# A change to a kernel

A Trainium2 kernel in raw Bass. Each change is traced through the code before it is run; then its result is given, and at the end why.

## The inputs

From the reference program:

~~~python
D_MODEL = 1024
BATCH = 1
SEQ = 512
DEPTH = 1
MLA_HEADS = 8
MLA_NOPE = 64
MLA_ROPE = 32
MLA_V = 64
MLA_Q_LORA = 512
MLA_KV_LORA = 256
DIL_HEADS = 8
DIL_HEAD_DIM = 64
DIL_PATTERNS = ((128, 1), (512, 4), (2048, 16))
DIL_WIDTH = DIL_HEADS * DIL_HEAD_DIM
MIX_WIDTH = MLA_HEADS * MLA_V + DIL_WIDTH
IN_COLS = MLA_Q_LORA + MLA_KV_LORA + MLA_ROPE + 3 * DIL_WIDTH
SPLITS = (MLA_Q_LORA,
          MLA_Q_LORA + MLA_KV_LORA,
          MLA_Q_LORA + MLA_KV_LORA + MLA_ROPE,
          MLA_Q_LORA + MLA_KV_LORA + MLA_ROPE + DIL_WIDTH,
          MLA_Q_LORA + MLA_KV_LORA + MLA_ROPE + 2 * DIL_WIDTH)
D_FF = 2816
CONV_WIDTH = 3
ROPE_THETA = 10000.0
EPS = 1e-6
Q_BLOCK = 128
NEG_INF = -1e30
N_META = 16
SSM_WIDTH = 1024
SSM_GROUP = 16
SSM_GROUPS = SSM_WIDTH // SSM_GROUP
SSM_STATE = 64
DT_MIN = 1e-3
DT_MAX = 1e-1
HGRN_WIDTH = 1024
HGRN_HEAD_DIM = 128
HGRN_HEADS = HGRN_WIDTH // HGRN_HEAD_DIM
HGRN_CHUNK = 16
_drawn_inputs = setup_inputs
def setup_inputs(seed=0):
    out = dict(first_inputs(seed))
    for name, value in second_inputs(seed + 1).items():
        if name != "x":
            out[name + "_2"] = value
    return out
def setup_inputs(seed=0):
    import zlib
    import numpy as np
    out = dict(_drawn_inputs(seed))
    spreads = {}
    factors = {'g_mix_norm': 8.0,
     'g_q_lat': 8.0,
     'g_kv_lat': 8.0,
     'g_mla_q_nope': 8.0,
     'g_mla_q_pe': 8.0,
     'g_mla_k_nope': 8.0,
     'g_mla_k_pe': 8.0,
     'g_dil_q': 8.0,
     'g_dil_k': 8.0,
     'g_ffn_norm': 2.914,
     'b_conv': 7.138,
     'mix_norm_g_2': 3.794,
     'ssm_lambda_re_2': 64.0,
     'ssm_lambda_im_2': 26.2,
     'ssm_log_dt_2': 27.784,
     'ssm_b_re_2': 36.216,
     'ssm_b_im_2': 36.768,
     'ssm_c_re_2': 37.024,
     'ssm_c_im_2': 36.824,
     'hgrn_norm_g_2': 26.353,
     'ffn_norm_g_2': 12.32,
     'conv_b_2': 25.539,
     'final_norm_g_2': 8.117}
    for name, (base, spread) in spreads.items():
        noise = np.random.default_rng([zlib.crc32(name.encode()), seed]).standard_normal(out[name].shape)
        drawn = base * np.exp(spread * noise) if base else spread * noise
        out[name] = __import__('jax').numpy.asarray(drawn.astype(out[name].dtype))
    for name, factor in factors.items():
        out[name] = (out[name] * factor).astype(out[name].dtype)
    return out
~~~

## The kernel

This version passes the check below. Parts that the changes do not touch are left out, as marked.

~~~python
from contextlib import ExitStack
import numpy as np
import concourse.bass as bass
from concourse import mybir
ALU = mybir.AluOpType
ACT = mybir.ActivationFunctionType
F32 = mybir.dt.float32
F32R = mybir.dt.float32r
I32 = mybir.dt.int32
P = 128
D = 1024
KD = D // P
META = 16
SEQ = 512
T1, T2 = SEQ, META + SEQ
HT2 = T2 // 2
QB = SEQ // P
# ... lines 18 to 27 left out
HEADS = 8
HD = 64
RD = 32
# ... lines 31 to 38 left out
RING = 2
# ... lines 40 to 101 left out
class Plan:
# ... lines 103 to 121 left out
    def ahead(self, job):
        if job == 0:
            return []
        lo, hi = self.full[job - 2] if job > 1 else 0, self.full[job - 1]
# ... lines 126 to 134 left out
def make_plan():
# ... lines 136 to 145 left out
    p.shared("mv", 1, QB, 2)
    p.shared("dv", 4, QB)
# ... lines 148 to 170 left out
def emit(nc, A, out):
# ... lines 172 to 174 left out
    with ctx:
        def sem(name):
            return ctx.enter_context(nc.semaphore(name))
        base = -(-nc.sbuf_base // 64) * 64
        end = nc.sbuf_usable_end
        def at(name, shape, off, dt=F32):
            n = 4 * int(np.prod(shape[1:]))
            assert base + off + n <= end, (name, base + off + n - end)
            return nc.alloc_sbuf_tensor_at(name, shape, dt, offset=base + off)
# ... lines 184 to 189 left out
        small = at("small", [P, 64], o + 2400)
# ... lines 191 to 199 left out
        NZU = 3
        ZUO = o
        zu = at("zu", [P, NZU, T2], o)
        o += 4 * NZU * T2
# ... lines 204 to 207 left out
        rs = at("rs", [P, T2], o)
# ... lines 209 to 217 left out
        xrow = at("xrow", [P, QB, D], FREE)
        adab = [at(f"adab{i}", [P, 4, 256], FREE + 16384 + 4096 * i) for i in range(NADA)]
        Vm = at("Vm", [P, QB, 512], FREE + 38912)
        Vd = at("Vd", [P, QB, 512], FREE + 38912 + 8192)
        sqg = [at("sqg0", [P, NLN, T1], FREE + 38912 + 8192), at("sqg1", [P, NLN, T1], FREE + 38912)]
        prow = at("prow", [P, NBLK, P], ZREG)
        metar = at("metar", [META, D], ZREG + 8192)
        crows = at("crows", [KD, P], ZREG + 6144)
        xsq = at("xsq", [P, D], ZREG + 16384)
        diag = at("diag", [P, QB, P], ZREG + 20480)
        LAT = FREE + 38912 + 16384
# ... lines 229 to 232 left out
        TAB = LAT + 24576
        tab = at("tab", [P, 4, T1], TAB)
        acol = [at(f"acol{i}", [P, 256], TAB + 8192 + 1024 * i) for i in range(4)]
        posi = at("posi", [P, T1], TAB + 12288, I32)
        posf = at("posf", [P, T1], TAB + 14336)
        angt = at("angt", [P, 2, T1], TAB + 8192)
# ... lines 239 to 244 stand in the diff
        cv = at("cv", [P, 2, 2, T2], FREE + 67584 + 4256)
        R8 = 4 * KD * T2
# ... lines 247 to 293 left out
        Vt = at("Vt", [P, TB2, D], MD)
# ... lines 295 to 309 left out
        orow = at("orow", [P, QB, D], ZREG)
        gfin = at("gfin", [P, D], ZREG + 16384)
        sq3 = at("sq3", [P, 3, T1], FREE + 80384)
        ps = ctx.enter_context(nc.psum_tensor("ps", [P, 8, 512], F32))
# ... lines 314 to 319 left out
        def halves(T):
            return [(0, 0, T)] if T <= 512 else [(0, 0, HT2), (1, HT2, T)]
        def acc(n, T):
            s = 2 * (n % 2)
            return ps[:, s, 0:T] if T <= 512 else ps[:, s:s + 2, 0:HT2]
# ... lines 325 to 329 left out
            return ap if T <= 512 else ap.rearrange("p (a b) -> p a b", a=2)
        s_par2 = sem("s_par2")
# ... lines 332 to 338 stand in the diff
        marks = sem("marks")
        emptied = [sem(f"emptied{i}") for i in range(2)]
        ada_done, mod_mm, conv_mid = sem("ada_done"), sem("mod_mm"), sem("conv_mid")
        prow_t = sem("prow_t")
        xt_mm, xt_done = sem("xt_mm"), sem("xt_done")
        sq_done, stat_mm, rs_done = sem("sq_done"), sem("stat_mm"), sem("rs_done")
        zu_done, zhi_done, zlo_done = sem("zu_done"), sem("zhi_done"), sem("zlo_done")
# ... lines 346 to 384 left out
                                                           sem("ors_done"), sem("on_done"))
        og_done, ybhi_done, yblo_done, yahi_done, yalo_done = (
# ... lines 387 to 393 stand in the diff
                self.eng, self.sm, self.n, self.add = eng, sm, 0, None
            def __call__(self, ins):
# ... lines 396 to 403 left out
        def plus(n, i, step):
            return n if i is None else i * step + n
        def wait_emptied(eng, n, i=None, step=4):
            if n >= 2:
                eng.wait_ge(emptied[n % 2], plus(n // 2, i, step // 2))
        def wait_job_out(eng, n, i=None, step=4):
            eng.wait_ge(emptied[n % 2], plus(n // 2 + 1, i, step // 2))
        def spill_no(name, j):
            return KD * SPILLED.index(name) + j
# ... lines 413 to 420 left out
        NORMS = [
            dict(src=lambda k: tok(xT, k, T1), K=8, T=T1, gain=lambda k: gsc[:, 0, k:k + 1],
                 shift=lambda k: mod[:, k:k + 1], hi=lambda k: zhi[:, k, 0:T1], lo=lambda k: zlo[:, k, 0:T1]),
            dict(src=lat_src, K=4, T=T1, gain=lambda k: col("g_ql", k), shift=None,
                 hi=lambda k: lhi[:, k, :], lo=lambda k: llo[:, k, :]),
            dict(src=lambda k: lat_src(4 + k), K=2, T=T1, gain=lambda k: col("g_kvl", k), shift=None,
                 hi=lambda k: lhi[:, 4 + k, :], lo=lambda k: llo[:, 4 + k, :]),
            dict(src=lambda k: tok(xT, k, T1), K=8, T=T1, gain=lambda k: gsc[:, 1, k:k + 1],
                 shift=lambda k: mod[:, 24 + k:25 + k], hi=lambda k: zhi[:, k, 0:T1], lo=lambda k: zlo[:, k, 0:T1]),
            dict(src=lambda k: xT[:, k, :], K=8, T=T2, gain=lambda k: col("g_mix2", k), shift=None,
                 hi=lambda k: zhi[:, k, :], lo=lambda k: zlo[:, k, :]),
            dict(src=lambda k: xT[:, k, :], K=8, T=T2, gain=lambda k: col("g_ffn2", k), shift=None,
                 hi=lambda k: zhi[:, k, :], lo=lambda k: zlo[:, k, :]),
        ]
        nbase = [0]
        for s in NORMS:
            nbase.append(nbase[-1] + s["K"] * (2 if len(nbase) > 3 else 1))
        sbase = [max(b - KD, 0) for b in nbase]
        def half(n, h):
            w = (T1 if n in (3, 6) else T2) // 2
            return slice(h * w, h * w + w)
        def job_half(n, h):
            return slice(0, HT2 - META) if n == 4 and h == 0 else slice(HT2 - META, T1) if n == 4 else half(n, h)
# ... lines 444 to 449 stand in the diff
            T = T1 if n == 6 else T2
            return zu[:, 2, 0:T] if i == 0 else sq[:, i - 1, 0:T]
        SQ0, ADD0, RS0, STAT0 = ({n: b + (n - 3) * m for n in range(3, 7)} for b, m in ((6, 9), (0, 6), (3, 2), (6, 2)))
        RES = {3: "wo", 4: "b1down2", 5: "out", 6: "b2down2"}
        GROUPS = [
            dict(tiles=[0, 1, 2, 3], gain=["gdq"] * 4, ones="b64", w=64, rot=True),
            dict(tiles=[4, 5, 6, 7], gain=["gdk"] * 4, ones="b64", w=64, rot=True),
            dict(tiles=[16, 17, 18], gain=["gqp", "gqp", "gkp"], ones="b32", w=32, rot=True),
            dict(tiles=[12, 13, 14, 15], gain=["gkn"] * 4, ones="b64", w=64, rot=False),
            dict(tiles=[8, 9, 10, 11], gain=["gqn"] * 4, ones="b64", w=64, rot=False),
# ... lines 460 to 469 left out
        J, U = plan.job0, plan.unit0
        SCAN_STEPS = NC5 - 2
# ... lines 472 to 477 stand in the diff
            c = base + 2 * (t % 4) + r
            return small[:, c:c + 1]
# ... lines 480 to 490 left out
        w_ada, w_in, w_qb, w_kvb, w_o = (kpn(A[n][0]) for n in ("w_ada", "w_in", "w_q_b", "w_kv_b", "w_o"))
# ... lines 492 to 527 left out
        def stage_free(eng, n, i=None, step=4):
            if n < NST:
                return
            eng.wait_ge(split_done, plus(plan.loads[n - NST][1] + 1, i, step))
# ... lines 532 to 554 left out
        def ffn_loads(eng, f):
            up, down = kpn(A[f["up"]][0]), kpn(A[f["down"]][0])
            for kind, c, n in FFN_ORDER:
                n0 = plan.w_load[U[f["key"] + kind + str(c)]]
                if f["g2"] is None and (kind, c) == ("down", 2):
                    eng.wait_ge(marks, plan.full[J[f["key"] + "up2"] + 11])
                    eng.dma_start(gfin[:, :], A["final_norm_g_2"].rearrange("(a d) -> a d", a=1).to_broadcast([P, D]))\
# ... lines 562 to 571 left out
        def _(sp):
            sp.dma_start(cst[:, 0:3 * P], A["consts"][:, 0:3 * P]).then_inc(s_cst, 16)
            for t in range(QB):
                sp.dma_start(xrow[:, t, :], A["x"][0, t * P:(t + 1) * P, :]).then_inc(s_xin, 16)
            def ada_block(u):
                r, kind, half = u // 4, u // 2 % 2, u % 2
# ... lines 578 to 582 left out
                sp.dma_start(adab[u % NADA][:, :, :], w_ada[:, 4 * half:4 * half + 4, c0:c0 + 256]).then_inc(bulk_in[u % 8], 16)
# ... lines 584 to 673 left out
            for t in range(QB):
# ... lines 675 to 679 left out
            sp.wait_ge(s_out, 16 * QB)
        @block.scalar
        def _(act):
            link = Chain(act, a_link)
            def split_hi(u, i=None, step=4):
                slot, value = plan.landed[plan.w_load[u]]
                act.wait_ge(landed[slot], plus(value, i, 16 * step // NST))
                if u >= NHL:
                    act.wait_ge(marks, plus(plan.free[u - NHL], i, step))
                act.activation(whi[u % NHL][:], stage[slot][:], ACT.Copy).then_inc(hi_done, 1)
            def square_tile(n, j):
                wait_job_out(act, J[RES[n]] + j)
                if j >= 3:
                    act.wait_ge(acc_done, ADD0[n] + j - 2)
                T = T1 if n in (3, 6) else T2
                act.activation(square(n, 1 + j % 2 if j else 0), tok(xT, j, T), ACT.Square).then_inc(sq_done, 1)
            def square_last(n, h):
                if h == 0:
                    act.wait_ge(acc_done, ADD0[n] + 5)
                    act.wait_ge(res_half, n - 2)
# ... lines 700 to 726 stand in the diff
            for name, src, k in PARAMS:
                flat = A[src].rearrange("a b c -> (a b c)" if len(A[src].shape) == 3 else
# ... lines 729 to 735 left out
            act.wait_ge(prow_t, 1)
            act.activation(csil[:, :], ps[:, 2, 0:KD], ACT.Silu).then_inc(act_setup, 1)
            act.wait_ge(pads, 1)
            act.wait_ge(s_xin, 16 * QB)
            for t in range(QB):
                link(act.activation(xsq[:, :], xrow[:, t, :], ACT.Square, accum_out=small[:, 48 + t:49 + t]))
            link(act.activation(small[:, 52:56], small[:, 48:52], ACT.Ln, scale=1.0 / D, bias=small[:, 0:1]))
# ... lines 743 to 749 stand in the diff
                for u in plan.ahead(J[name] + j):
                    split_hi(u)
            def z_high(n, k):
                s, b = NORMS[n], nbase[n]
                act.wait_ge(zu_done, b + k + 1)
                act.activation(s["hi"](k), zu[:, (b + k) % NZU, 0:s["T"]], ACT.Identity,
                               bias=s["shift"](k) if s["shift"] else 0.0).then_inc(zhi_done, 1)
# ... lines 757 to 761 left out
            def raw(name, j, split=True):
# ... lines 763 to 768 left out
                if name[0:2] == "qn" and j == 0:
                    act.wait_ge(ada_done, KD - 1 if name == "qn01" else KD)
                if i == 0:
                    if g in (0, 1):
                        act.wait_ge(stat_mm, sbase[g + 2])
                    elif g >= 2:
# ... lines 775 to 778 left out
                else:
                    gain = GROUPS[g]["gain"][i]
                    act.activation(HT[:, t, :], src, ACT.Identity, scale=col(gain), bias=0.0).then_inc(emptied[job % 2], 1)
            def lat_scale(n):
                s = NORMS[n]
                act.wait_ge(stat_mm, sbase[n + 1])
                act.wait_ge(zu_done, nbase[n])
                link(act.activation(rs[:, 0:T1], ps[:, 3 + n, :], ACT.Ln, scale=1.0 / (s["K"] * P), bias=small[:, 0:1]))
                act.activation(rs[:, 0:T1], rs[:, 0:T1], ACT.Exp, scale=-0.5).then_inc(rs_done, 1)
            def group_log(g):
# ... lines 789 to 791 left out
                act.activation(sqg[g % 2][:, 0:n, :], ps[:, 4:4 + n, :], ACT.Ln, scale=1.0 / s["w"], bias=small[:, 0:1])\
                    .then_inc(gln_done, 1)
            def group_exp(g):
                n = len(GROUPS[g]["tiles"])
                act.wait_ge(gln_done, g + 1)
                act.activation(sqg[g % 2][:, 0:n, :], sqg[g % 2][:, 0:n, :], ACT.Exp, scale=-0.5).then_inc(grs_done, 1)
# ... lines 798 to 856 left out
            for t in range(NS + 5):
# ... lines 858 to 870 left out
                if t >= 7 and t % QB == 3:
                    m = (t - 7) // QB
                    act.wait_ge(at_o, QB * m + QB)
# ... lines 874 to 879 left out
            def ffn(b):
                f = FFNS[b]
                T, key = f["T"], f["key"]
                for kind, c, n in FFN_ORDER:
# ... lines 884 to 887 left out
                    if b == 0 and kind == "down" and c:
                        for j in range(8):
# ... lines 890 to 896 left out
                            if c == 2 and j in (3, 5, 7):
                                into_columns(j // 2 - 1)
# ... lines 899 to 911 left out
            def up_job(f, c, job0, pair0, i, j):
# ... lines 913 to 920 left out
                if j % 2:
# ... lines 922 to 927 left out
                    elif f["key"] != "b1":
# ... lines 929 to 941 left out
            def into_columns(b):
                act.wait_ge(xe_t, b + 1)
                if b >= 4:
                    act.wait_ge(e_mm, b - 3)
                act.activation(WE[b % 4][:, :, :, :].rearrange("p q c k -> p (q c k)").rearrange("p (b k) -> p b k", b=2),
                               ps[:, 6:8, :], ACT.Copy).then_inc(we_done, 1)
            ffn(0)
            norm(4)
            def u_job(j):
# ... lines 951 to 954 left out
                for b in range(2):
                    ins = act.activation(uD[j % 4][:, :, b * NC5 // 2:(b + 1) * NC5 // 2],
                                         ps[:, 2 * (n % 2) + b, 0:HT2].rearrange("p (c j) -> p j c", j=LC), ACT.Copy)
# ... lines 958 to 973 left out
            def k_evac(b):
                act.wait_ge(k_mm, b + 1)
                if b >= 2:
                    act.wait_ge(tt_in[b % 2], 16 * LC * (b // 2))
                act.activation(K16[b % 2][:, :, :].rearrange("p (q r) k -> p r q k", r=2),
# ... lines 979 to 989 stand in the diff
                    into_columns(7)
                spilled("q", j, ACT.Copy)
# ... lines 992 to 1010 left out
            def gate_log(h):
                act.wait_ge(hgate_in[h // 2], 16)
                act.activation(LF[:, h, :], KH[:, h, :], ACT.Ln, scale=gsc[:, 3, h:h + 1],
                               bias=gsc[:, 2, h:h + 1]).then_inc(lf_done, 1)
            def gate_exps(h):
# ... lines 1016 to 1020 left out
                act.activation(LF[:, h, :], LF[:, h, :], ACT.Exp, scale=-1.0).then_inc(em_done, 1)
# ... lines 1022 to 1032 left out
            for h in range(TB2, HEADS):
# ... lines 1034 to 1045 left out
            for h in range(HEADS):
# ... lines 1047 to 1061 left out
            heads_out(HEADS - 1)
# ... lines 1063 to 1067 left out
            act.wait_ge(o_mm, HEADS)
            for j in range(8):
                ahead("glu", j)
                if j % 2:
                    for h in (j - 1, j):
                        act.wait_ge(ostat_mm, h + 1)
                        act.activation(wide(KH[:, h, :], T2), ps[:, 4 + 2 * (h % 2):6 + 2 * (h % 2), 0:HT2], ACT.Ln,
                                       scale=1.0 / P, bias=small[:, 0:1]).then_inc(oln_done, 1)
# ... lines 1076 to 1083 left out
            act.wait_ge(oln_done, HEADS)
            for j in range(8):
                ahead("sp", j)
                if j == 0:
                    for h in range(HEADS):
                        act.activation(KH[:, h, :], KH[:, h, :], ACT.Exp, scale=-0.5).then_inc(ors_done, 1)
# ... lines 1090 to 1110 left out
            for h in range(2):
# ... lines 1112 to 1114 left out
                act.activation(r, r, ACT.Exp, scale=-0.5).then_inc(rs_done, 1)
# ... lines 1116 to 1122 left out
        def _(pe):
# ... lines 1124 to 1146 left out
            pe.transpose(ps[:, 2, 0:KD], crows[:, :], const("ident", KD, KD)).then_inc(prow_t, 1)
            pe.wait_ge(s_xin, 16 * QB)
            for k in range(KD):
                if k >= 2:
                    pe.wait_ge(xt_done, k - 1)
                for t in range(QB):
# ... lines 1153 to 1159 left out
            mm.then_inc(prow_t, 1)
# ... lines 1161 to 1164 left out
            mm.then_inc(prow_t, 1)
            def last_job(n, x_hi, x_lo, ks, between=None, behind=None):
# ... lines 1167 to 1170 left out
                for h in range(2):
# ... lines 1172 to 1179 left out
                    mm.then_inc(marks if h else half_mm, 1)
# ... lines 1181 to 1185 left out
            def half_stats(n, h):
                def parts(q, i):
                    if n < 6:
                        return [(ps[:, 4 + q, 0:half(n, q).stop // (q + 1)], const("ones"), square(n, i)[:, half(n, q)])]
                    return [(ps[:, 4 + q, t:t + 1], square(n, i)[:, (2 * q + t) * P:(2 * q + t + 1) * P], const("ones", n=1))
                            for t in range(2)]
                pe.wait_ge(acc_done, ADD0[n] + 6)
# ... lines 1193 to 1205 left out
            def first_pair(n, name):
# ... lines 1207 to 1211 left out
                for h in range(2):
                    c = half(n, h)
                    for k in range(KD):
                        pe.wait_ge(zlo_done, nbase[n] + KD * h + k + 1)
# ... lines 1216 to 1223 left out
            def block_sums(r):
                if r in (1, 2):
                    pe.wait_ge(xt_done, KD)
                if r == 3:
                    pe.wait_ge(dve_setup, 3)
# ... lines 1229 to 1239 left out
            def first_products(k):
                pe.wait_ge(zlo_done, k + 1)
# ... lines 1242 to 1248 left out
                        mm.then_inc(marks, 1)
            block_sums(0)
# ... lines 1251 to 1257 stand in the diff
                if k in (1, 3):
                    block_sums(2 + k // 2)
            def ada_sums(g):
                pe.wait_ge(ada_done, KD * (g - 1))
                if g > 2:
                    pe.wait_ge(mod_read, g - 2)
                else:
                    pe.wait_ge(gsin_done, len(ROTS))
                for k in range(KD):
                    mm = pe.matmul(ps[:, 3 if g < 4 else 7, k:k + 1], asum[g][:, k * P:(k + 1) * P], const("ones", n=1), start=True, stop=True)
                mm.then_inc(mod_mm, 1)
# ... lines 1269 to 1299 left out
            def group_rot(g, p):
# ... lines 1301 to 1306 left out
                if (g, p) != (0, 0):
                    pe.wait_ge(gsin_done, ROTS.index((g, p)))
# ... lines 1309 to 1336 left out
            pe.wait_ge(zlo_done, nbase[3])
# ... lines 1338 to 1355 left out
            ada_sums(2)
            tokens_out("mv", 1, QB, *kvl, 2, 2, at={1: 4})
            tokens_out("dv", 4, QB, zx(zhi), zx(zlo), KD, 2)
            ada_sums(3)
# ... lines 1360 to 1387 left out
            def values(q):
                kind, hp, i = STEPS[q]
                V = Vm if kind == "mla" else Vd
                m = q // QB
# ... lines 1392 to 1405 left out
            for t in range(NS + 4):
                if t < NS:
# ... lines 1408 to 1410 left out
                if 3 <= t < NS + 3:
                    turn(t - 3)
# ... lines 1413 to 1419 stand in the diff
                T = f["T"]
                for kind, c, n in FFN_ORDER:
# ... lines 1422 to 1424 left out
                    if b == 0 and kind == "down" and c:
                        if c == 1:
                            ssm_turn()
                        for j in range(8 if c == 1 else 7):
                            gemm(name, j, zx(ghi[c % 2]), zx(glo[c % 2]), T, ks=CH[c])
                            if c == 2 and j in (2, 4, 6):
                                turn_xe(j // 2 - 1)
# ... lines 1432 to 1434 left out
                    if b == 1 and kind == "down":
                        hi, lo = real(ghi[c % 2]), real(glo[c % 2])
                        for j in range(8 if c < 2 else 7):
                            gemm(name, j, hi, lo, T1, ks=CH[c])
# ... lines 1439 to 1444 left out
                    if (kind, c) == ("up", 0):
                        first_pair(5 if b else 3, name)
                        if b == 0:
                            ada_sums(5)
# ... lines 1449 to 1462 left out
            def turn_out(j):
# ... lines 1464 to 1466 left out
                for t in range(QB):
# ... lines 1468 to 1470 left out
            def turn_last(h):
                if h == 0:
                    pe.wait_ge(res_half, 4)
# ... lines 1474 to 1490 left out
            def turn_xe(b):
                pe.wait_ge(xe_re, b + 1)
                pe.wait_ge(xe_done, b + 1)
                if b:
                    pe.wait_ge(we_done, b)
                else:
                    pe.wait_ge(s5_bb, 1)
                for q in range(BP):
                    for c in range(2):
                        k = 2 * q + c
                        mm = pe.transpose(ps[:, 6 + k // 4, (k % 4) * P:(k % 4 + 1) * P], XE[b % 2][:, q, c, :],
                                          const("ident"))
                mm.then_inc(xe_t, 1)
            def chunk_ends(b):
# ... lines 1505 to 1513 left out
                                           WE[b % 4][:, q, c, r * SP:(r + 1) * SP], U5[:, 2 * (BP * b + q) + r, :],
                                           start=True, stop=True)
# ... lines 1516 to 1524 stand in the diff
                    turn_xe(j)
# ... lines 1526 to 1619 left out
            def head_deltas(h, b):
                if b == 0:
                    pe.wait_ge(ko_done, h + 1)
                elif NB64 * h + 2 * b > 2:
# ... lines 1624 to 1628 left out
            def head_values(h):
                pe.wait_ge(sT_done, 3 * min(h + 2, HEADS))
# ... lines 1631 to 1649 left out
            for h in range(HEADS):
# ... lines 1651 to 1665 left out
            head_values(HEADS - 1)
            for j in range(8):
                gemm("glu", j, zx(zhi), zx(zlo), T2, fresh=(ylo_done, 0) if j == 0 else None)
                if j % 2 == 0:
                    for h in (j, j + 1):
                        pe.wait_ge(osq_done, h + 1)
                        if h == 0:
                            pe.wait_ge(o_done, HEADS)
                        if h == 1:
                            pe.wait_ge(st_done, NB64 * HEADS)
                        if h >= 2:
                            pe.wait_ge(oln_done, h - 1)
                        for b, t0, t1 in halves(T2):
                            mm = pe.matmul(ps[:, 4 + 2 * (h % 2) + b, 0:HT2], const("ones"), KH[:, h, t0:t1],
# ... lines 1680 to 1690 left out
        def _(dve):
            link = Chain(dve, v_link)
            def split_lo(u, i=None, step=4):
                dve.wait_ge(hi_done, plus(u + 1, i, step))
                dve.tensor_tensor(wlo[u % NHL][:], stage[plan.w_load[u] % NST][:], whi[u % NHL][:].bitcast(F32),
                                  ALU.subtract).then_inc(split_done, 1)
            def residual_last(n, gate):
                job = J[RES[n]] + 7
                for h in range(2):
                    if h == 0:
                        dve.wait_ge(half_mm, n - 2)
# ... lines 1702 to 1711 left out
                    ins.then_inc(emptied[job % 2] if h else res_half, 1)
            def norm(n):
                s = NORMS[n]
                wait_residual(dve, RES[n], 8)
                dve.wait_ge(res_half, n - 2)
# ... lines 1717 to 1723 stand in the diff
                for h in range(2):
# ... lines 1725 to 1735 stand in the diff
            misc = cst[:, CONST["misc"]:CONST["misc"] + P]
            def table(w):
# ... lines 1738 to 1747 left out
            def column(r, kind, k):
# ... lines 1749 to 1757 left out
                elif k < 3:
# ... lines 1759 to 1772 left out
            dve.wait_ge(act_setup, 1)
# ... lines 1774 to 1778 left out
            dve.wait_ge(act_setup, 2)
            for t in range(QB):
                ins = dve.tensor_scalar(diag[:, t, :], const("ident"), small[:, 56 + t:57 + t], None, ALU.mult)
            ins.then_inc(dve_setup, 1)
            dve.wait_ge(prow_t, 2)
            dve.tensor_copy(par[:, 0:NROWS], ps[:, 1, 0:NROWS]).then_inc(dve_setup, 1)
            dve.wait_ge(dve_setup, 2)
            link(dve.tensor_scalar(mod[:, 8:16], par[:, ROW["b_ada"] + 8:ROW["b_ada"] + 16], 1.0, None, ALU.add))
            dve.wait_ge(prow_t, 3)
            dve.tensor_copy(xT[:, :, 0:META], ps[:, 7, 0:KD * META].rearrange("p (k t) -> p k t", k=KD))\
               .then_inc(dve_setup, 1)
            def z_unit(n, k):
                s, b = NORMS[n], nbase[n]
                if b + k >= NZU:
                    dve.wait_ge(zlo_done, b + k - NZU + 1)
                dve.scalar_tensor_tensor(out=zu[:, (b + k) % NZU, 0:s["T"]], in0=s["src"](k), scalar=s["gain"](k),
                                         in1=rs[:, 0:s["T"]], op0=ALU.mult, op1=ALU.mult).then_inc(zu_done, 1)
            def z_low(n, k):
                s, b = NORMS[n], nbase[n]
                dve.wait_ge(zhi_done, b + k + 1)
                dve.scalar_tensor_tensor(out=s["lo"](k), in0=zu[:, (b + k) % NZU, 0:s["T"]],
                                         scalar=s["shift"](k) if s["shift"] else 0.0, in1=s["hi"](k).bitcast(F32),
                                         op0=ALU.add, op1=ALU.subtract).then_inc(zlo_done, 1)
# ... lines 1802 to 1826 left out
            z_unit(0, 7)
            z_low(0, 6)
# ... lines 1829 to 1835 stand in the diff
                    dve.tensor_scalar(asum[g][:, :], w[:, :], csil[:, k:k + 1], None, ALU.mult).then_inc(ada_done, 1)
                else:
                    dve.wait_ge(ada_done, a - 16)
                    dve.scalar_tensor_tensor(out=asum[g][:, :], in0=w[:, :], scalar=csil[:, k:k + 1], in1=asum[g][:, :],
                                             op0=ALU.mult, op1=ALU.add).then_inc(ada_done, 1)
# ... lines 1841 to 1847 left out
            def rotated(g, p):
                t0, n, w = piece(g, p)
                i = ROTS.index((g, p))
# ... lines 1851 to 1872 left out
            ada(16)
# ... lines 1874 to 1882 left out
            ada(17)
# ... lines 1884 to 1889 left out
            ada(18)
            ahead("dq", 3)
            ada(19)
            ada(20)
# ... lines 1894 to 1900 left out
            ada(21)
# ... lines 1902 to 1907 left out
            ada(22)
# ... lines 1909 to 1916 left out
            ada(23)
# ... lines 1918 to 1922 left out
            for j in range(QB):
                ahead("mv", j)
            ahead("dv", 0)
            ada(24)
            scaled(4)
            for j in range(1, QB):
                ahead("dv", j)
            for a in range(25, 32):
                ada(a)
            read_mod(3)
            def masked(q, r):
                kind, hp, i = STEPS[q]
                w = (i + 1) * P
                scale = (HD + RD if kind == "mla" else HD) ** -0.5
# ... lines 1937 to 1939 left out
                dve.tensor_tensor_reduce(pb[:, q % 4, r, 0:w], ps[:, 2 * (q % 2) + r, 0:w],
                                         cst[:, CONST[kind] + 512 - w:CONST[kind] + 512], -scale, 3e38, ALU.add,
                                         ALU.min, least(q, r)).then_inc(at_mask, 1)
# ... lines 1943 to 1948 stand in the diff
                if 1 <= t <= NS:
                    q = t - 1
# ... lines 1951 to 1953 left out
                    dve.reciprocal(small[:, 32 + 2 * (q % 4):34 + 2 * (q % 4)], small[:, 16 + 2 * (q % 4):18 + 2 * (q % 4)])\
                       .then_inc(at_rec, 1)
                if 3 <= t < NS + 3:
# ... lines 1957 to 1962 left out
                if t >= 8 and t % QB == 0:
                    m = (t - 8) // QB
# ... lines 1965 to 1967 left out
            def residual(job, T, gate, m, i, base):
# ... lines 1969 to 1974 left out
                else:
                    ins = dve.tensor_tensor(x, acc(job, T), x, ALU.add)
# ... lines 1977 to 1990 stand in the diff
            read_mod(5)
            dve.wait_ge(mod_read, 4)
# ... lines 1993 to 2036 left out
            def rows_out(j):
                dve.wait_ge(ot_mm, j + 1)
                dve.tensor_tensor(orow[:, :, j * P:(j + 1) * P], ps[:, 6 + j % 2, :].rearrange("p (t d) -> p t d", d=P),
                                  gfin[:, j * P:(j + 1) * P].unsqueeze(1).to_broadcast([P, QB, P]), ALU.mult)\
# ... lines 2041 to 2092 left out
            def ssm_params(step):
                bb = (over_h(co_re), over_h(co_im), braw[:, 0, :, :], braw[:, 1, :, :], temp(pta, PAIRS * SH, PAIRS),
                      temp(ptb, PAIRS * SH, PAIRS))
                if step == 0:
# ... lines 2097 to 2104 left out
                elif step == 1:
# ... lines 2106 to 2116 left out
                elif step == 3:
# ... lines 2118 to 2134 left out
                elif step == 4:
# ... lines 2136 to 2139 left out
                elif step == 5:
                    product_im(BB[:, 1, :, :], *bb)
                elif step == 6:
# ... lines 2143 to 2148 left out
                elif step == 7:
# ... lines 2150 to 2152 left out
                elif step == 8:
                    link(dve.tensor_scalar(Pw[:, 1, :, :], Pw[:, 1, :, :], -1.0, None, ALU.mult))
                    link(dve.tensor_copy(AA[:, :, 0, 0], Pw[:, 0, LC, :]))
                    link(dve.tensor_copy(AA[:, :, 0, 1], Pw[:, 1, LC, :]))
# ... lines 2157 to 2163 stand in the diff
                if b >= 2:
                    dve.wait_ge(xe_t, b - 1)
                shape = [P, BP, LC, SH]
                o = XE[b % 2][:, :, 0, :].rearrange("p q (j h) -> p q j h", h=SH)
                t = xt[:, :, :].rearrange("p q (j h) -> p q j h", h=SH)
                pw = [Pr[:, c, :, q].rearrange("p j q -> p q j").unsqueeze(3).to_broadcast(shape) for c in range(2)]
                bb = [BB[:, c, q, :].unsqueeze(2).to_broadcast(shape) for c in range(2)]
                link(dve.tensor_tensor(o, pw[0], bb[0], ALU.mult))
                link(dve.tensor_tensor(t, pw[1], bb[1], ALU.mult))
                dve.tensor_tensor(o, o, t, ALU.subtract).then_inc(xe_re, 1)
                dve.wait_ge(xe_re, b + 1)
# ... lines 2175 to 2216 left out
                    dve.tensor_tensor(nxt, nxt, sc5[:, :, :, 1], ALU.add).then_inc(scan_done, 1)
            for j in range(8):
# ... lines 2219 to 2226 stand in the diff
                    ends_out(4 + j)
                if j == 3:
# ... lines 2229 to 2265 left out
            for h in range(HEADS):
# ... lines 2267 to 2272 left out
            for h in range(HEADS):
                into_gates(h)
            dve.wait_ge(kin_done, HEADS)
            dve.wait_ge(dec_done, HEADS)
# ... lines 2277 to 2300 left out
            for h in range(HEADS):
# ... lines 2302 to 2387 left out
            for h in range(2):
# ... lines 2389 to 2394 left out
                dve.tensor_scalar(orow[:, 2 * h + 1, :], orow[:, 2 * h + 1, :], small[:, 49 + 2 * h:50 + 2 * h], None, ALU.mult)\
                   .then_inc(fin_done, 1)
        @block.gpsimd
        def _(pool):
            pool.dma_start(posi[:, :], A["positions"][0:1, :].to_broadcast([P, SEQ])).then_inc(s_pos, 16)
            pool.memset(small[:, 0:8], EPS).then_inc(pads, 1)
# ... lines 2401 to 2406 left out
            def ada_load(a):
                if a in (16, 17):
# ... lines 2409 to 2418 stand in the diff
                pool.wait_ge(grot_mm, ROTS.index((g, p)) + 1)
                pool.wait_ge(tab_done, 1)
                pool.tensor_tensor(HT[:, t0:t0 + n, :], HT[:, t0:t0 + n, :],
                                   tab[:, w:w + 1, :].to_broadcast([P, n, T1]), ALU.mult).then_inc(gcos_done, 1)
            for a in range(16, 23):
                ada_load(a)
            cosines(*ROTS[0])
            cosines(*ROTS[1])
            ada_load(23)
            for g, p in ROTS[2:]:
                cosines(g, p)
            for a in range(24, 34):
                ada_load(a)
            for t in range(NS):
                w = (STEPS[t][2] + 1) * P
                pool.wait_ge(at_rec, t + 1)
# ... lines 2435 to 2448 stand in the diff
            pool.wait_ge(zlo_done, nbase[4])
            lam = lambda n: A[n][0].rearrange("(q r) p -> q (r p)", r=2)
# ... lines 2451 to 2479 left out
            pool.wait_ge(zlo_done, nbase[5])
# ... lines 2481 to 2509 left out
            def keys_out(h):
                pool.wait_ge(kin_done, h + 1)
                pool.wait_ge(dec_done, HEADS + 1)
# ... lines 2513 to 2536 left out
            def value_rows(h, b):
# ... lines 2538 to 2540 left out
                else:
                    pool.wait_ge(dec_done, HEADS)
# ... lines 2543 to 2571 left out
            pool.wait_ge(o_mm, HEADS)
# ... lines 2573 to 2587 left out
def kernel(**inputs):
# ... lines 2589 to 2592 left out
    for name in INPUTS + ["consts"]:
        a = host_constants() if name == "consts" else np.ascontiguousarray(inputs[name])
        arrays[f"in_{name}_dram"] = a
        A[name] = nc.dram_tensor(f"in_{name}_dram", a.shape, mybir.dt.from_np(a.dtype), kind="ExternalInput").ap()
# ... lines 2597 to 2599 left out
~~~

## The check

Each version is built for the chip and then run in the instruction-level simulator with its race detector on. The run must end, and the outputs must be finite and agree with the reference within bounds. A version can fail by a data race, a semaphore race, a deadlock, NaN or inf, wrong values, a read of memory that it has not written, or a refusal by the build. The simulator fills memory that was never written with NaN and refuses most reads of bytes that still belong to an earlier tile.

## Change 1, to the kernel above

~~~diff
--- before.py
+++ after.py
@@ -239,6 +239,7 @@
         asum = {g: at(f"asum{g}", [P, D], b) for g, b in ((2, TAB + 8192), (3, ZUO + 8192), (4, TAB + 8192), (5, TAB + 12288))}
         rtp = at("rtp", [P, 2, T1], TAB + 8192 + 4096)
         ring = [[at(f"ring{n}{i}", [P, D], b + 4096 * i) for i in range(RING)] for n, b in enumerate((FREE + 16384, ZUO))]
+        wide_ring = ring[1] + [at(f"ring1{2 + i}", [P, D], TAB + 4096 * i) for i in range(2)]
         ghi = [at(f"ghi{i}", [P, 8, T2], FREE + 16896 * i, F32R) for i in range(2)]
         glo = [at(f"glo{i}", [P, 8, T2], FREE + 33792 + 16896 * i, F32R) for i in range(2)]
         ub = at("ub", [P, 2, 2 + T2], FREE + 67584)
@@ -332,7 +333,7 @@
         s_xin, s_cst, s_par, s_meta = sem("s_xin"), sem("s_cst"), sem("s_par"), sem("s_meta")
         bulk_in = [sem(f"bulk_in{i}") for i in range(8)]
         s_cst2, s_pos, s_c, acol_done = sem("s_cst2"), sem("s_pos"), sem("s_c"), sem("acol_done")
-        act_setup, dve_setup, rs_mm = sem("act_setup"), sem("dve_setup"), sem("rs_mm")
+        act_setup, dve_setup = sem("act_setup"), sem("dve_setup")
         ring_in = [sem(f"ring_in{i}") for i in range(RING)]
         landed = [sem(f"landed{i}") for i in range(NST)]
         hi_done, split_done = sem("hi_done"), sem("split_done")
@@ -387,7 +388,7 @@
             sem("og_done"), sem("ybhi_done"), sem("yblo_done"), sem("yahi_done"), sem("yalo_done"))
         mrg_done, mrghi_done, mrglo_done = sem("mrg_done"), sem("mrghi_done"), sem("mrglo_done")
         fin_done, ot_mm, ot_done, s_out = sem("fin_done"), sem("ot_mm"), sem("ot_done"), sem("s_out")
-        half_mm, res_half, acc_done = sem("half_mm"), sem("res_half"), sem("acc_done")
+        half_mm, res_half, acc_done, rln_done = sem("half_mm"), sem("res_half"), sem("acc_done"), sem("rln_done")
         gfin_in, act_fin = sem("gfin_in"), sem("act_fin")
         class Chain:
             def __init__(self, eng, sm):
@@ -444,6 +445,9 @@
         def x_half(n, k, h):
             c = half(n, h)
             return xT[:, k, META + c.start:META + c.stop] if n in (3, 6) else xT[:, k, c]
+        def z_slot(n, u):
+            w = half(n, 0).stop
+            return zu[:, u % 6 // 2, u % 2 * HT2:u % 2 * HT2 + w]
         def square(n, i):
             if n == 3:
                 return sq3[:, i, :]
@@ -472,6 +476,10 @@
         TS2 = [0, P, 2 * P, 3 * P, T2 - P]
         STEPS = [(kind, hp, i) for kind in ("dil", "mla") for hp in range(HEADS // 2) for i in range(QB)]
         NS = len(STEPS)
+        def ring_slot(a):
+            g = a // KD
+            return ring[0][a % RING] if g == 2 else wide_ring[a % 4] if g == 4 else ring[1][a % RING]
+        SUM_STEPS = [t for t in range(HEADS // 2 * QB, NS) if t % QB >= 2]
         def least(t, r):
             return small[:, 8 + 2 * (t % 4) + r:9 + 2 * (t % 4) + r]
         def total(t, r, base=16):
@@ -700,27 +708,33 @@
                 else:
                     wait_job_out(act, J[RES[n]] + 7)
                 act.activation(square(n, 2)[:, half(n, h)], x_half(n, 7, h), ACT.Square).then_inc(sq_done, 1)
-            def scale_half(n, h):
+            def log_half(n, h):
                 c = half(n, h)
                 act.wait_ge(stat_mm, STAT0[n] + h + 1)
-                link(act.activation(rs[:, c], ps[:, 4 + h, 0:c.stop - c.start], ACT.Ln, scale=1.0 / D, bias=small[:, 0:1]))
+                act.activation(rs[:, c], ps[:, 4 + h, 0:c.stop - c.start], ACT.Ln, scale=1.0 / D, bias=small[:, 0:1])\
+                   .then_inc(rln_done, 1)
+            def exp_half(n, h):
+                c = half(n, h)
+                act.wait_ge(rln_done, 2 * (n - 3) + h + 1)
                 act.activation(rs[:, c], rs[:, c], ACT.Exp, scale=-0.5).then_inc(rs_done, 1)
             def z_half(n, h, k):
                 s, u = NORMS[n], nbase[n] + KD * h + k
                 act.wait_ge(zu_done, u + 1)
-                act.activation(s["hi"](k)[:, half(n, h)], zu[:, u % NZU, half(n, h)], ACT.Identity,
+                act.activation(s["hi"](k)[:, half(n, h)], z_slot(n, u), ACT.Identity,
                                bias=s["shift"](k) if s["shift"] else 0.0).then_inc(zhi_done, 1)
             def norm(n):
                 square_tile(n, 6)
                 act.activation(small[:, 60:61], small[:, 0:1], ACT.Ln)
                 square_last(n, 0)
-                scale_half(n, 0)
+                log_half(n, 0)
+                exp_half(n, 0)
                 square_last(n, 1)
-                for k in range(3):
+                for k in range(KD):
                     z_half(n, 0, k)
-                scale_half(n, 1)
-                for k in range(3, KD):
-                    z_half(n, 0, k)
+                    if k == 2:
+                        log_half(n, 1)
+                    elif k == 5:
+                        exp_half(n, 1)
                 for k in range(KD):
                     z_half(n, 1, k)
             act.dma_start(crows[:, :], A["c"][0].rearrange("(k p) -> k p", p=P)).then_inc(s_c, 16)
@@ -743,7 +757,7 @@
             act.activation(small[:, 56:60], small[:, 52:56], ACT.Exp, scale=-0.5).then_inc(act_setup, 1)
             split_hi(0)
             split_hi(1)
-            act.wait_ge(rs_mm, 1)
+            act.wait_ge(prow_t, 4)
             act.activation(rs[:, 0:T1], ps[:, 3, :], ACT.Copy).then_inc(rs_done, 1)
             split_hi(2)
             def ahead(name, j):
@@ -979,11 +993,11 @@
                                ps[0:SH, 6:8, :].rearrange("p r (q k) -> p r q k", k=P), ACT.Copy).then_inc(k_out, 1)
             for j in range(8):
                 ahead("u", j)
-                if j == 0:
-                    into_columns(3)
                 if j >= 5:
                     into_columns(j - 1)
                 u_job(j)
+                if j == 2:
+                    into_columns(3)
             for j in range(8):
                 ahead("q", j)
                 if j == 0:
@@ -1251,7 +1265,7 @@
             pe.wait_ge(dve_setup, 1)
             for t in range(QB):
                 mm = pe.matmul(ps[:, 3, t * P:(t + 1) * P], const("ones"), diag[:, t, :], start=True, stop=True)
-            mm.then_inc(rs_mm, 1)
+            mm.then_inc(prow_t, 1)
             block_sums(1)
             for k in range(KD):
                 first_products(k)
@@ -1413,7 +1427,8 @@
             pe.wait_ge(mixlo, 8)
             for j in range(7):
                 gemm("wo", j, zx(mhi), zx(mlo), T1)
-            ada_sums(4)
+                if j == 1:
+                    ada_sums(4)
             last_job(3, zx(mhi), zx(mlo), KD)
             def ffn(b):
                 f = FFNS[b]
@@ -1516,9 +1531,10 @@
                 mm.then_inc(e_mm, 1)
             ffn(0)
             first_pair(4, "u")
-            turn_xe(3)
             for j in range(2, 8):
                 gemm("u", j, zx(zhi), zx(zlo), T2)
+                if j == 2:
+                    turn_xe(3)
                 if j >= 3:
                     chunk_ends(j - 3)
                 if j >= 4:
@@ -1717,7 +1733,7 @@
                 def low(h, k):
                     u, c = nbase[n] + KD * h + k, half(n, h)
                     dve.wait_ge(zhi_done, u + 1)
-                    dve.scalar_tensor_tensor(out=s["lo"](k)[:, c], in0=zu[:, u % NZU, c],
+                    dve.scalar_tensor_tensor(out=s["lo"](k)[:, c], in0=z_slot(n, u),
                                              scalar=s["shift"](k) if s["shift"] else 0.0,
                                              in1=s["hi"](k)[:, c].bitcast(F32), op0=ALU.add, op1=ALU.subtract)\
                        .then_inc(zlo_done, 1)
@@ -1725,11 +1741,12 @@
                     dve.wait_ge(rs_done, RS0[n] + h + 1)
                     for k in range(KD):
                         u, c = nbase[n] + KD * h + k, half(n, h)
-                        dve.wait_ge(zlo_done, u - NZU + 1)
-                        dve.scalar_tensor_tensor(out=zu[:, u % NZU, c], in0=x_half(n, k, h), scalar=s["gain"](k),
+                        dve.wait_ge(zlo_done, max(u - 5, nbase[n]))
+                        dve.scalar_tensor_tensor(out=z_slot(n, u), in0=x_half(n, k, h), scalar=s["gain"](k),
                                                  in1=rs[:, c], op0=ALU.mult, op1=ALU.mult).then_inc(zu_done, 1)
-                        if k:
-                            low(h, k - 1)
+                        if k >= 2:
+                            low(h, k - 2)
+                    low(h, KD - 2)
                     low(h, KD - 1)
             for counter in (conv_done, glo_done):
                 dve.sem_inc(counter, 1)
@@ -1829,7 +1846,7 @@
             z_low(0, 7)
             def ada(a):
                 g, k = divmod(a, KD)
-                w = ring[0 if g == 2 else 1][a % RING]
+                w = ring_slot(a)
                 dve.wait_ge(ring_in[a % RING], 16 * ((a - 16) // RING + 1))
                 if k == 0:
                     dve.wait_ge(mod_mm, 4 if g < 4 else 5)
@@ -1943,6 +1960,8 @@
             for t in range(NS + 5):
                 if 6 <= t < 9:
                     split_lo(U["wo"] + t - 6)
+                if t in SUM_STEPS:
+                    ada(32 + SUM_STEPS.index(t))
                 if t < NS:
                     masked(t, 0)
                     masked(t, 1)
@@ -1977,14 +1996,13 @@
                 ins.then_inc(emptied[job % 2], 1)
             for j in range(8):
                 split_lo(U["wo"] + 3 + j)
-                ada(32 + 2 * j)
-                ada(33 + 2 * j)
-                if j == 7:
+                ada(40 + j)
+                if j == 2:
                     read_mod(4)
                     dve.wait_ge(mod_read, 3)
                     link(dve.scalar_tensor_tensor(out=gsc[:, 1, :], in0=mod[:, 32:40], scalar=1.0,
                                                   in1=par[:, ROW["g_ffn"]:ROW["g_ffn"] + 8], op0=ALU.add, op1=ALU.mult))
-                else:
+                if j < 7:
                     residual(J["wo"] + j, T1, 16, j, None, 0)
             residual_last(3, 16)
             norm(3)
@@ -2157,7 +2175,7 @@
                     link(dve.tensor_scalar(AA[:, :, 1, 0], Pw[:, 1, LC, :], -1.0, None, ALU.mult))
                     dve.tensor_copy(AA[:, :, 1, 1], Pw[:, 0, LC, :]).then_inc(s5_bb, 1)
                     dve.wait_ge(s5_bb, 1)
-                elif step in (9, 11, 13, 15):
+                elif step in (9, 11, 13):
                     xe_real(step // 2 - 4)
             def xe_real(b):
                 q = slice(BP * b, BP * b + BP)
@@ -2219,8 +2237,8 @@
                 ahead("u", j)
                 if j >= 4:
                     ends_out(j - 4)
-                if j in (0, 1, 5, 6):
-                    xe_real(4 + j if j < 2 else j + 1)
+                if j in (0, 1, 3, 5, 6):
+                    xe_real({0: 3, 1: 4, 3: 5, 5: 6, 6: 7}[j])
             for j in range(8):
                 ahead("q", j)
                 if j < 4:
@@ -2409,10 +2427,15 @@
                     pool.wait_ge(mod_mm, 4)
                 elif a in (24, 25):
                     pool.wait_ge(zlo_done, nbase[3])
-                if a >= 16 + RING:
+                if a in (34, 35):
+                    pool.wait_ge(ring_in[a % RING], 16 * ((a - 16) // RING))
+                elif 36 <= a < 42:
+                    pool.wait_ge(ada_done, a - 19)
+                    pool.wait_ge(ring_in[a % RING], 16 * ((a - 16) // RING))
+                elif a >= 16 + RING:
                     pool.wait_ge(ada_done, a - 15 - RING)
                 g, k = divmod(a, KD)
-                pool.dma_start(ring[0 if g == 2 else 1][a % RING][:, :], w_ada[:, k, g * D:(g + 1) * D])\
+                pool.dma_start(ring_slot(a)[:, :], w_ada[:, k, g * D:(g + 1) * D])\
                     .then_inc(ring_in[a % RING], 16)
             def cosines(g, p):
                 t0, n, w = piece(g, p)
@@ -2435,14 +2458,18 @@
                 for r in range(2):
                     pool.tensor_scalar(pb[:, t % 4, r, 0:w], pb[:, t % 4, r, 0:w], total(t, r, 32), None, ALU.mult)\
                         .then_inc(at_p, 1)
+                if t in (8, 12):
+                    ada_load(34 + (t - 8) // 4)
+                if t in SUM_STEPS and t < NS - QB:
+                    ada_load(36 + SUM_STEPS.index(t))
             def add_square(n, j):
                 pool.wait_ge(sq_done, SQ0[n] + j + 1)
                 if j > 1:
                     pool.wait_ge(acc_done, ADD0[n] + j - 1)
                 pool.tensor_tensor(square(n, 0), square(n, 0), square(n, 1 + j % 2), ALU.add).then_inc(acc_done, 1)
             for j in range(7):
-                ada_load(34 + 2 * j)
-                ada_load(35 + 2 * j)
+                if j < 6:
+                    ada_load(42 + j)
                 if j:
                     add_square(3, j)
             plink = Chain(pool, p_link)
~~~

### Trace

1. The diff, hunk by hunk.
 - `wide_ring`: the two `ring[1]` slots plus 4096-byte tiles at TAB and TAB+4096.
 - `rs_mm` is dropped; `prow_t` reaches 4 instead. `rln_done` is new.
 - `z_slot`: six half-width slots in `zu`. `ring_slot` and `SUM_STEPS` are new.
 - ScalarE norm: log and exp are split. VectorE norm: `low` lags by two.
 - `into_columns(3)`, `turn_xe(3)` and `xe_real(3)`, `xe_real(4)`, `xe_real(5)` move.
 - `ada_sums(4)` moves behind wo job 1, `read_mod(4)` to j == 2.
 - Column sums 32 to 39 move into the attention loop; the loads follow, with new waits.

2. `prow_t`. Printed increments on PE are the `crows` transpose, two `mm.then_inc(prow_t, 1)`, and now the `diag` matmul. Readers wait 1 (Silu), 2 (`par`), 3 (`xT` meta), 4 (rs copy). All four come from one queue, and the Trainium skill's TensorE page says matmuls complete in program order. The values match one by one.

3. Ring memory. TAB = FREE+79872, so the new tiles cover FREE+79872 to FREE+88064, exactly `tab` (4·512·4 = 8192 bytes). Is `tab` still read? Its printed readers are `cosines` on Pool, before the loop, and the rotation work on VectorE. Load 34 is issued at Pool t = 8 after `at_rec` ≥ 9, which VectorE gives after all rotations, and attention consumes the rotated `HT`. Closed. `sq3` at FREE+80384 to 86528 overlaps both new tiles. Its first write is `square_tile(3, 0)` after the wo job 0 residual, which VectorE issues after `ada(39)` at t = 31 and after `ada(40)`. VectorE is strict FIFO, so the last tile read precedes. Attention buffers in the left-out layout lines cannot be compared.

4. Loads by number. `SUM_STEPS` = 18, 19, 22, 23, 26, 27, 30, 31 for a = 32 to 39. `ada(a)` brings `ada_done` to a−15.
 - a = 34: waits `ring_in[0]` ≥ 144, nine loads (16 to 32), so load 32 has landed; its tile is new. a = 35 likewise.
 - a = 36: slot 0, previous user 32; waits `ada_done` ≥ 17, the value after `ada(32)`, and `ring_in[0]` ≥ 160 = ten loads.
 - a = 38: tile TAB, previous user 34; waits 19 = 34−15.
 - a = 40: `ring[1][0]`, previous user 36; waits 21 and 192 = twelve loads.
 - a = 41: previous user 37; waits 22.
 - a = 42: waits 25, after `ada(40)`, which itself waited for its landing.
 So each parity semaphore has one DMA in flight, avoiding the shared-semaphore hazard the Trainium skill's DMA page describes.

5. Can Pool and VectorE block each other? Pool at t = 18 waits `at_rec` 19, given at VectorE t = 19, after `ada(32)`; load 36 then needs only 17. Pool t = 27 needs `ada(37)`, run at VectorE t = 27, while `at_rec` 28 comes at t = 28. `ada(38)` at t = 30 uses load 38 from Pool t = 22. In wo, Pool j = 0 waits for `ada(40)`, VectorE j = 0; load 47 at Pool j = 5 waits for `ada(45)`, VectorE j = 5. Every arrow points back.

6. Sums. `ada(32)` waits `mod_mm` ≥ 5, that is `ada_sums(2)`, the reader of `asum[2]` at the same TAB+8192. `ada_sums(4)` waits `ada_done` ≥ 24, reached by `ada(39)`; `ada_sums(5)` waits 32, reached by `ada(47)`. VectorE at j = 2 needs `ada_sums(4)`, which follows PE gemm 1; residuals 0 and 1 are already issued. Bank 7 is away from wo's banks 0 and 2, and `mixlo` ≥ 8 closes attention before. `gsc[:, 1, :]` has no earlier printed reader.

7. z slots. `nbase` = 0, 8, 12, 14, 30, 46, 62. Slot u reuses that of u−6; the wait `max(u - 5, nbase[n])` says `low` of u−6 is done. For n = 3, h = 0, k = 6, u = 20: waits 15, `low(0)`, issued at k = 2. For h = 1, k = 0, u = 22: waits 17, issued. Last trip u = 29 waits 24, `low` of u = 23, issued in time. Columns 0:264 and 264:528 are disjoint. `low(k-2)` waits for ScalarE's `z_half`, which itself waits only on `zu_done`. ScalarE's `log_half(n, 1)` needs second-half squares it has already issued.

8. Does a half-width slot hit live squares? `square(n, 0)` for n ≥ 4 is `zu[:, 2, 0:T]`. For n = 5, u = 46 gives slot 4 (`zu[:, 2, 0:264]`) and u = 47 gives 264:528, still in h = 0. Formerly h = 0 touched only columns of half 0. The VectorE wait is `rs_done` for half 0, hence `stat_mm` for half 0, which followed `acc_done` ADD0+6, so Pool's adds are over. PE must also have read both halves of `square(n, 0)` by then. The matmuls in `half_stats` are left out. `def parts(q, i)` takes its half as an argument beside `h`, which fits the i = 0 products of both halves being issued at h == 0, with only tile 7's square left for h; in-order PE completion would then make half 0's `stat_mm` cover them. The printed lines do not settle it.

9. log and exp. `rln_done` is 2(n−3)+h+1, two per norm for n = 3, 4, 5, issued in that order. `exp_half(n, 1)` writes half 1 of `rs` while VectorE reads half 0. VectorE's half 1 waits `rs_done`, which exp still raises.

10. The XE chain. Steps 9, 11, 13 give b = 0, 1, 2; b = 3 runs at u j = 0 and waits `xe_t` ≥ 2, met in down. PE `turn_xe(3)` after gemm 2 needs `xe_re` ≥ 4 and `we_done` ≥ 3, both earlier. ScalarE `into_columns(3)` after `u_job(2)` needs `xe_t` ≥ 4. `xe_real(5)` at j = 3 needs the same, after VectorE's `ahead("u", 3)`. `turn_xe(4)` needs `we_done` ≥ 4, `xe_real(6)` at j = 5 needs `xe_t` ≥ 5 from PE j = 4, `xe_real(7)` needs 6 from j = 5, and `chunk_ends(3)` at j = 6 needs WE[3]. No cycle.

11. Weighing. Ring counts, deadlock chains and moved sums close on printed lines. The riskiest new access is `z_slot` writing all of `zu[:, 2]` during half 0; it is held by `rs_done` of half 0 provided PE reads both halves of the sum first, as `parts(q, i)` suggests. If not, a data race would come first. A pass is the likelier forecast.

Verdict before the run: it passes the check (chance of passing: 70 in 100).

### Result

The version passed the check. It also gave the right result on a Trainium2 chip.

## Why change 1 passed

A near version failed with a data race:

~~~text
RaceCondition: Single-core race (core 0)
WRITE(sq3_206) without proper synchronization with prior op WRITE(ring12_120) that updates ring_in0 to 224, but this WRITE only waited on ring_in0 >= 208. The prior op is SDMA packets on SWDGE queue 0 (qPoolDynamic) engines 0,1,2,3,4,5,6,7,8,9,10,11,12,13,14,15 (#44 on engine 0).
Prior Instruction I-17997 :  PL DMACopy wait:S[ring_in0]>=208 out=[dt.float32@ring12_120_set:[[1024, 128], [1, 1024]]] in=[dt.float32@in_w_ada_dram_set+1577984:[[6144, 128], [1, 1024]]] queue=qPoolDynamic mode=Copy oob_is_err=True cce_op=AluOpType.bypass single_packet=False ant_dge_precooked=False  update:S[ring_in0]+=16
[cut]
~~~

From that version to this one:

~~~diff
--- before.py
+++ after.py
@@ -479,5 +479,5 @@
         def ring_slot(a):
             g = a // KD
-            return ring[0][a % RING] if g == 2 else ring[1][a % RING] if g == 3 else wide_ring[a % 4]
+            return ring[0][a % RING] if g == 2 else wide_ring[a % 4] if g == 4 else ring[1][a % RING]
         SUM_STEPS = [t for t in range(HEADS // 2 * QB, NS) if t % QB >= 2]
         def least(t, r):
@@ -2430,5 +2430,5 @@
                 if a in (34, 35):
                     pool.wait_ge(ring_in[a % RING], 16 * ((a - 16) // RING))
-                elif a >= 36:
+                elif 36 <= a < 42:
                     pool.wait_ge(ada_done, a - 19)
                     pool.wait_ge(ring_in[a % RING], 16 * ((a - 16) // RING))
@@ -2461,5 +2461,5 @@
                 if t in (8, 12):
                     ada_load(34 + (t - 8) // 4)
-                if t in SUM_STEPS:
+                if t in SUM_STEPS and t < NS - QB:
                     ada_load(36 + SUM_STEPS.index(t))
             def add_square(n, j):
@@ -2469,6 +2469,6 @@
                 pool.tensor_tensor(square(n, 0), square(n, 0), square(n, 1 + j % 2), ALU.add).then_inc(acc_done, 1)
             for j in range(7):
-                if j < 4:
-                    ada_load(44 + j)
+                if j < 6:
+                    ada_load(42 + j)
                 if j:
                     add_square(3, j)
~~~

The easiest place to break is TAB. `sq3` starts at FREE+80384, and `ring12`, the third entry of `wide_ring`, covers FREE+79872 to FREE+83968. `square(3, 0)` lies wholly inside it. `ring_slot` protects this: only `g == 4` takes `wide_ring[a % 4]`. The last DMAs into the TAB tiles are loads 38 and 39, and VectorE consumes both in attention (t = 30 and 31). The first square waits for the wo job 0 residual, which VectorE issues later.

The near version sent g = 5 to `wide_ring` as well. The message's source offset 1577984 is 2·128·6144 + 5·1024, hence g = 5, k = 2, load 42, the fourteenth on `ring_in0` (224). That load went into `ring12` from the attention loop. `ada(40)` had proved only 208; `ada(42)` comes at j = 2, after residual 0 has released the first square. So the `sq3` write, likely that square, had no order with the DMA.

Now load 42 goes to `ring[1][0]`. Its previous user there is 40, so `36 <= a < 42` leaves it to the wait `ada_done` ≥ 25. `ada(40)` meets that only in wo, and so loads 42 and 43 moved out of attention to `ada_load(42 + j)`. The rule is from code and message: a write that overlaps the tile of a DMA load must be ordered after that load has completed, here by a wait that covers the DMA's full count.

The trace in hindsight. The forecast was right. Step 3 decided it: it set `sq3` against the two TAB tiles and closed on `ada(39)` and `ada(40)` preceding the first square. Step 4 supplied the other half by placing load 40 in `ring[1][0]`, and its waits 144, 160, 192, 21, 22 and 25 recount correctly. Step 3 left the attention buffers uncompared, and step 8 guessed at the left-out `half_stats` lines; the pass settles both for the simulated run, and the chip gave the right result. Step 3 did not spell out that a g = 5 load in a TAB tile would race.

To carry over. When a ring of DMA slots is widened into memory that another buffer takes later, find the last load into each borrowed slot and check that the later buffer's first writer is ordered after that load's full semaphore count, not merely after an earlier load on the same semaphore.
